# A change to a kernel

A Trainium2 kernel in Tile. Each change is traced through the code before it is run; then its result is given, and at the end why.

## The inputs

From the reference program:

~~~python
D_MODEL = 1024
BATCH = 1
SEQ = 1024
DEPTH = 2
DEC_BATCH = 1
DEC_SEQ = 512
PAST_LEN = 128
N_MIXERS = 2
HEAD_DIM = 64
E_MIX = D_MODEL
A_GROUPS = ((128, 1), (512, 4), (2048, 16))
N_GROUPS_A = len(A_GROUPS)
H_A = E_MIX // HEAD_DIM
BLK_A = 64
QKV_A = 3 * N_GROUPS_A * E_MIX
IN_A = QKV_A + E_MIX
H_B = E_MIX // HEAD_DIM
KV_B = 4
REP_B = H_B // KV_B
WIN_B = 128
BLK_B = 128
DQ_B = H_B * HEAD_DIM
DKV_B = KV_B * HEAD_DIM
IN_B = DQ_B + 2 * DKV_B + E_MIX
N_LAYERS_A = (DEPTH + 1) // 2
N_LAYERS_B = DEPTH // 2
DEEPNORM_ALPHA = (2.0 * DEPTH) ** 0.25
DEEPNORM_BETA = (8.0 * DEPTH) ** -0.25
LN_EPS = 1e-5
kernel_name = "hybrid_dilated_swa_gqa_encoder"
_drawn_inputs = setup_inputs
def setup_inputs(seed: int = 0) -> dict:
    key = jax.random.key(seed)
    ks = jax.random.split(key, 15)
    f32 = jnp.float32
    d_sc = D_MODEL ** -0.5
    e_sc = E_MIX ** -0.5
    return {
        "x_prompt": jax.random.normal(ks[0], (BATCH, SEQ, D_MODEL), f32),
        "x_sample": jax.random.normal(ks[1], (DEC_BATCH, DEC_SEQ, D_MODEL), f32),
        "c_prompt": jax.random.normal(ks[2], (BATCH, D_MODEL), f32),
        "c_sample": jax.random.normal(ks[3], (DEC_BATCH, D_MODEL), f32),
        "w_mod": jax.random.normal(ks[4], (DEPTH, D_MODEL, 3 * D_MODEL), f32) * (0.5 * d_sc),
        "b_mod": jax.random.normal(ks[5], (DEPTH, 3 * D_MODEL), f32) * 0.01,
        "ln_g": 1.0 + 0.02 * jax.random.normal(ks[6], (DEPTH, D_MODEL), f32),
        "ln_b": 0.02 * jax.random.normal(ks[7], (DEPTH, D_MODEL), f32),
        "w_in_a": jax.random.normal(ks[8], (N_LAYERS_A, D_MODEL, IN_A), f32) * d_sc,
        "w_out_a": jax.random.normal(ks[9], (N_LAYERS_A, E_MIX, D_MODEL), f32) * (e_sc * DEEPNORM_BETA),
        "w_in_b": jax.random.normal(ks[10], (N_LAYERS_B, D_MODEL, IN_B), f32) * d_sc,
        "w_out_b": jax.random.normal(ks[11], (N_LAYERS_B, E_MIX, D_MODEL), f32) * (e_sc * DEEPNORM_BETA),
        "sink_b": jax.random.normal(ks[12], (N_LAYERS_B, H_B), f32),
    }
def setup_inputs(seed=0):
    import zlib
    import numpy as np
    out = dict(_drawn_inputs(seed))
    spreads = {}
    factors = {'b_mod': 32.658, 'sink_b': 33.016}
    for name, (base, spread) in spreads.items():
        noise = np.random.default_rng([zlib.crc32(name.encode()), seed]).standard_normal(out[name].shape)
        drawn = base * np.exp(spread * noise) if base else spread * noise
        out[name] = __import__('jax').numpy.asarray(drawn.astype(out[name].dtype))
    for name, factor in factors.items():
        out[name] = (out[name] * factor).astype(out[name].dtype)
    return out
~~~

## The kernel

This version passes the check below. Parts that the changes do not touch are left out, as marked.

~~~python
from collections import deque
from contextlib import ExitStack
import numpy as np
import concourse.bass as bass
import concourse.tile as tile
from concourse import mybir
from concourse._compat import with_exitstack
F32 = mybir.dt.float32
F32R = mybir.dt.float32r
AF = mybir.ActivationFunctionType
ALU = mybir.AluOpType
D = 1024
NK = D // 128
NP = 8
NH = 16
DH = 64
ALPHA = 4.0 ** 0.25
EPS = 1e-5
SLOTS = 6
NSLAB = 45
EARLY = 4
HUGE = 8e30
SLOPES = [float(np.float32(2.0 ** (-8.0 * i / NH))) for i in range(1, NH + 1)]
def patterns():
    def fill(t, k, dil, reach):
        rel = np.abs(k[None, :] - t[:, None])
        return np.where((rel % dil == 0) & (rel <= reach), -8.0 * rel, -HUGE).astype(np.float32)
    out = []
    i = np.arange(128)
    for nr in (8, 4):
        for a in range(nr // 4):
            t = 4 * a + nr * i
            out.append(fill(t, np.concatenate([4 * c + nr * i for c in range(nr // 4)]), 4, 256))
            out.append(fill(t, t, 16, 1024))
    out.append(fill(i, np.arange(256) - 64, 1, 64))
    out.append(fill(i, np.arange(384) - 128, 1, 128))
    return np.ascontiguousarray(np.concatenate(out, axis=1))
P23 = {1024: 0, 512: 768}
PG1 = 1024
PB = 1280
class Slabs:
    def __init__(self, pool, n):
        self.pool, self.free, self.of, self.n = pool, deque(range(n)), {}, 0
        self.low = n
    def get(self, dtype=F32, shape=(128, 1024)):
        assert self.free, [t.name for _, t in self.of.values()]
        i = self.free.popleft()
        self.low = min(self.low, len(self.free))
        self.n += 1
        t = self.pool.tile(list(shape), dtype, tag=f"slab{i}", name=f"s{self.n}_{i}")
        self.of[id(t)] = (i, t)
        return t
    def put(self, *tiles):
        for t in tiles:
            i, _ = self.of.pop(id(t))
            self.free.append(i)
@with_exitstack
def trunk(ctx: ExitStack, tc: tile.TileContext, x_p, x_s, c_p, c_s, w_mod, b_mod, ln_g, ln_b,
          w_in_a, w_out_a, w_in_b, w_out_b, sink_b, pat_d, id_d, y_p, y_s):
    nc = tc.nc
    PSUM = bass.MemoryType.PSUM
    const = ctx.enter_context(tc.tile_pool(name="const", bufs=1))
    wk = ctx.enter_context(tc.tile_pool(name="wk", bufs=2))
    slab_pool = ctx.enter_context(tc.tile_pool(name="slabs", bufs=1))
    dram = ctx.enter_context(tc.tile_pool(name="scratch", bufs=1, space=bass.MemoryType.DRAM))
    pj = ctx.enter_context(tc.tile_pool(name="pj", bufs=2, space=PSUM))
    ps_s = ctx.enter_context(tc.tile_pool(name="ps_s", bufs=2, space=PSUM))
    ps_t = ctx.enter_context(tc.tile_pool(name="ps_t", bufs=3, space=PSUM))
    ps_o = ctx.enter_context(tc.tile_pool(name="ps_o", bufs=1, space=PSUM))
    slabs = Slabs(slab_pool, NSLAB)
    TOK = {"p": 1024, "s": 512}
    REQ = {"p": 0, "s": 1}
    x_in = {("p", 0): x_p[0], ("s", 0): x_s[0]}
    for r in "ps":
        x_in[r, 1] = dram.tile([TOK[r], D], F32, name=f"x1_{r}")
    y_out = {"p": y_p[0], "s": y_s[0]}
    g_d = {(r, l): dram.tile([NP, 128, TOK[r]], F32, name=f"g_{r}{l}") for r in "ps" for l in range(2)}
    gate_d = {(r, l): dram.tile([D], F32, name=f"gate_{r}{l}") for r in "ps" for l in range(2)}
    ident = const.tile([128, 128], F32, name="ident")
    pat = const.tile([128, 1024], F32, name="pat")
    mhalf = const.tile([128, 1], F32, name="mhalf")
    sinks = const.tile([128, NH], F32, name="sinks")
    ones = const.tile([128, 32], F32, name="ones")
    sc = const.tile([128, NK, 32], F32, name="sc")
    modT = [const.tile([128, 2, 24], F32, name=f"modT{l}") for l in range(2)]
    bT = [const.tile([128, 24], F32, name=f"bT{l}") for l in range(2)]
# ... lines 87 to 89 left out
    def slot():
        now[0] += 1
        due = [f for t, f in delayed if t <= now[0]]
        delayed[:] = [(t, f) for t, f in delayed if t > now[0]]
        for f in due:
            f()
        for q in list(queues):
            q.t += 1
            while q.left and q.done * q.slots < q.t * q.n:
                q.step()
            if not q.left:
                queues.remove(q)
    def after(n, f):
        delayed.append((now[0] + n, f))
    class Queue:
        def __init__(self, tasks, slots):
            self.left, self.n, self.slots, self.t, self.done = deque(tasks), len(tasks), slots, 0, 0
        def step(self):
            f = self.left.popleft()
            self.done += 1
            if f is not None:
                f()
    def spread(tasks, slots):
        q = Queue(tasks, slots)
        queues.append(q)
        return q
    def flush(q):
        while q.left:
            q.step()
        if q in queues:
            queues.remove(q)
    def drain():
        while delayed or queues:
            slot()
    turn = [0]
    def copy(out, in_):
        turn[0] ^= 1
        if turn[0]:
            nc.scalar.activation(out, in_, AF.Copy)
        else:
            nc.vector.tensor_copy(out, in_)
    def load_c():
        rows = slabs.get()
        crow = rows[0:16, 0:128]
        nc.sync.dma_start(crow[0:8], c_p[0].rearrange("(k p) -> k p", p=128))
        nc.sync.dma_start(crow[8:16], c_s[0].rearrange("(k p) -> k p", p=128))
        return rows
    def make_sc(rows):
        crow, th = rows[0:16, 0:128], rows[0:16, 128:256]
        nc.scalar.activation(th, crow, AF.Tanh, scale=0.5)
        nc.vector.scalar_tensor_tensor(th, th, 1.0, crow, ALU.add, ALU.mult)
        nc.vector.tensor_scalar(th, th, 0.5, None, ALU.mult)
        t = ps_t.tile([128, 512], F32, tag="t", name="t")
        nc.tensor.transpose(t[:, 0:16], th, ident[0:16, 0:16])
        nc.vector.memset(sc, 0.0)
        nc.vector.tensor_copy(sc[:, :, 0:2].rearrange("p k r -> p r k"),
                              t[:, 0:16].rearrange("p (r k) -> p r k", r=2))
    def load_b(l, rows):
        brow = rows[0:24, 256 + 128 * l:384 + 128 * l]
        nc.sync.dma_start(brow, b_mod[l].rearrange("(k p) -> k p", p=128))
        return brow
    def make_b(l, brow):
        t = ps_t.tile([128, 512], F32, tag="t", name="t")
        nc.tensor.transpose(t[:, 0:24], brow, ident[0:24, 0:24])
        nc.vector.tensor_copy(bT[l], t[:, 0:24])
        nc.vector.tensor_scalar(bT[l][:, 8:16], bT[l][:, 8:16], 1.0, None, ALU.add)
    def load_mod(l, third, k):
        t = slabs.get()
        nc.sync.dma_start(t, w_mod[l, k * 128:(k + 1) * 128, third * D:(third + 1) * D])
        return t
    def mod_mm(ts):
        a = ps_t.tile([128, 512], F32, tag="t", name="t")
# ... lines 162 to 171 left out
        m = wk.tile([128, 512], F32, tag="stg", name="modrow")
        nc.scalar.activation(m, a, AF.Copy)
        return m
    def mod_add(ts, acc, k, r, c):
        o, w = (t[:, c * 512:(c + 1) * 512] for t in (acc[r], ts[k]))
        if k:
            nc.vector.scalar_tensor_tensor(o, w, sc[:, k, r:r + 1], o, ALU.mult, ALU.add)
        else:
            nc.vector.tensor_scalar(o, w, sc[:, k, r:r + 1], None, ALU.mult)
        if (r, c) == (1, 1):
            slabs.put(ts[k])
    def mod_sum(acc):
        a = ps_t.tile([128, 512], F32, tag="t", name="t")
        for c in range(2):
            for r in range(2):
                g = 2 * c + r
                nc.tensor.matmul(a[32 * g:32 * g + 32, :], lhsT=ones, rhs=acc[r][:, c * 512:(c + 1) * 512],
                                 start=True, stop=True, tile_position=(0, 32 * g))
        slabs.put(*acc)
        m = wk.tile([128, 512], F32, tag="stg", name="modrow")
        nc.scalar.activation(m, a, AF.Copy)
        return m
    def mod_tr(l, third, m, parts=2):
        t = ps_t.tile([128, 4, 128], F32, tag="t", name="t")
        for cb in range(4):
            nc.tensor.transpose(t[:, cb, :], m[:, cb * 128:(cb + 1) * 128], ident)
        u = wk.tile([128, 4, 128], F32, tag="stg", name="modcol")
# ... lines 199 to 211 left out
    U = {}
    def u_alloc(r, l, h=None):
        if h is None:
            for part in range(2):
                for k in range(NK):
                    U[r, l, part, k] = slabs.get(F32R)
        else:
            for k in range(NK):
                U[r, l, h, k] = slabs.get(F32R, (128, 2, 512))
    def u_free(r, l, hs=range(2)):
        for h in hs:
            for k in range(NK):
                if (r, l, h, k) in U:
                    slabs.put(U.pop((r, l, h, k)))
    def u_cols(r, l, k, part, c0, n):
        if (r, l) == ("p", 0):
            t = U[r, l, part, k]
        else:
            t = U[r, l, c0 // 512, k][:, part]
            c0 %= 512
        return t[:, c0:c0 + n]
    turn2 = [0]
    def u_split(r, l, k, s, c0, n):
        hi, lo = (u_cols(r, l, k, part, c0, n) for part in range(2))
        nc.scalar.activation(hi, s, AF.Copy)
        turn2[0] ^= 1
        (nc.vector if l == 0 and turn2[0] else nc.gpsimd).tensor_tensor(lo, s, hi.bitcast(F32), ALU.subtract)
    def u_make(r, l, h, k, xs, b0=0):
        n = len(xs)
        t = ps_t.tile([128, 4, 128], F32, tag="t", name="t")
        for b in range(n):
            nc.tensor.transpose(t[:, b, :], xs[b][:, k * 128:(k + 1) * 128], ident)
        s = wk.tile([128, 512], F32, tag="stg", name="ustg")[:, :128 * n]
        m = modT[l][:, REQ[r], :]
        nc.scalar.activation(s, t[:, :n].rearrange("p b t -> p (b t)"), AF.Identity,
                             bias=m[:, k:k + 1], scale=m[:, 8 + k:9 + k])
        u_split(r, l, k, s, 512 * h + 128 * b0, 128 * n)
    def load_x(r, l, h, b0=0, n=4):
        xs = []
        for b in range(b0, b0 + n):
            t = slabs.get()
            if l == 0:
                rows = x_in[r, 0].rearrange("(m r) c -> r m c", m=128)[4 * h + b]
            else:
                rows = x_in[r, l][h * 512 + b * 128:h * 512 + b * 128 + 128, :]
            nc.sync.dma_start(t, rows)
            xs.append(t)
        return xs
    plan = []
    loads = []
    def chunk(srcs, groups, pre=None, post=None, deep=0, keep=None, how="pool"):
        plan.append((range(len(loads), len(loads) + len(srcs)), groups, pre, post, deep, keep))
        loads.extend((src, how) for src in srcs)
    raw_t, w_t, ahead = {}, {}, [0, 0]
    early, first_st = {}, {}
    def w_load():
        i = ahead[0]
        if i < len(loads):
            ahead[0] += 1
            src, _ = loads[i]
            k = src[0][2].shape[0] // 128
            t = slabs.get(F32, (128, k, D // k))
            for o, n, ap in src:
                nc.sync.dma_start(t[:, :, o:o + n], ap.rearrange("(k p) c -> p k c", p=128))
            raw_t[i] = t
    depth = [2]
    def w_fetch():
        while ahead[0] < min(ahead[1] + depth[0], len(loads)):
            w_load()
    def w_split():
        i = ahead[1]
        if i < len(loads):
            ahead[1] += 1
            t = raw_t.pop(i)
# ... lines 286 to 303 left out
    def run_plan():
        for i, (tiles, groups, pre, post, deep, keep) in enumerate(plan):
# ... lines 306 to 310 left out
            if keep is not None:
                keep.extend(ws)
            live = len(ws)
            most = 1 + deep + max(live, len(plan[i + 1][0]) if i + 1 < len(plan) else 0)
            for gi, (rows, ncol, operands, evac) in enumerate(groups):
                a = pj.tile([128, 512], F32, tag="a", name="a")[:rows, :ncol]
                per = 4 if ncol == 512 else 8
                for n, (lhsT, rhs) in enumerate(operands(ws)):
                    nc.tensor.matmul(a, lhsT=lhsT, rhs=rhs, start=(n == 0), stop=(n == 3 * NK - 1))
                    if n % per == per - 1 and n < 3 * NK - 1:
                        slot()
                        if n in (7, 15) and live + len(w_t) < most:
                            w_split()
                evac(a)
# ... lines 325 to 330 left out
    def proj(r, l, h, evac, done=None):
        def operands(ws):
            for k in range(NK):
                hi, lo = (w[:, k, :] for w in ws[0])
                u = [u_cols(r, l, k, part, 512 * h, 512) for part in range(2)]
                yield from ((hi, u[0]), (hi, u[1]), (lo, u[0]))
                if done:
                    done(k)
        return 128, 512, operands, evac
    def proj_v(r, l, c0, evac):
        def operands(ws):
            for k in range(NK):
                hi, lo = (w[:, k % 4, :] for w in ws[k // 4])
                u = [u_cols(r, l, k, part, c0, 128) for part in range(2)]
                yield from ((u[0], hi), (u[1], hi), (u[0], lo))
        return 128, 256, operands, evac
    def cols(ap):
        return [[(0, 128, ap)]]
    class Step:
        pass
    def att_a(s):
        ss = []
        nm = wk.tile([128, 2], F32, tag="nm", name="nm", bufs=4)
        s.P = []
        ts = [ps_s.tile([128, 384], F32, tag="s", name="s") for _ in range(2)]
        s.scores(ts)
        for h, t in enumerate(ts):
            p = wk.tile([128, 384], F32, tag="P", name="P", bufs=4)
            nc.vector.tensor_tensor_reduce(
                out=p[:, :s.n], in0=t[:, :s.n], in1=s.bias(h), op0=ALU.add, op1=ALU.max,
                scale=0.125, scalar=-3e38, accum_out=s.st[:, s.b, h, 0:1])
            s.P.append(p)
        nc.vector.tensor_scalar(nm, s.st[:, s.b, :, 0], -1.0, None, ALU.mult)
        for h in range(2):
            p = s.P[h]
            nc.scalar.activation(p[:, :s.n], p[:, :s.n], AF.Exp, bias=nm[:, h:h + 1],
                                 accum_out=s.st[:, s.b, h, 1:2])
    def att_b(s):
        if s.first:
            s.pair.PT = [wk.tile([128, 6, 128], F32, tag="PT", name="PT", bufs=4) for _ in range(2)]
        for h in range(2):
            t = ps_t.tile([128, 4, 128], F32, tag="t", name="t")
            pt = s.pair.PT[h][:, 0 if s.first else 3:]
            for i, (c0, n, r0, *_) in enumerate(s.keys):
                nc.tensor.transpose(t[0:r0 + n, i, :], s.P[h][:, c0 - r0:c0 + n], ident)
            i = 0
            while i < len(s.keys):
                _, n, r0, *_ = s.keys[i]
                j = i + 1
                while n == 128 and j < len(s.keys) and s.keys[j][1] == 128:
                    j += 1
                if h == 0:
                    nc.scalar.activation(pt[r0:r0 + n, i:j], t[r0:r0 + n, i:j], AF.Copy)
                else:
                    nc.vector.tensor_copy(pt[r0:r0 + n, i:j], t[r0:r0 + n, i:j])
                i = j
    def att_c(pair):
        o = ps_o.tile([128, 256], F32, tag="o", name="o")
        a, b = pair.steps
        at = {k[4]: i for i, k in enumerate(b.keys)}
        both = [(i, at[k[4]]) for i, k in enumerate(a.keys) if k[4] in at]
        ops = [(a.keys[i], slice(i, 4 + j, 3 + j - i), slice(0, 256)) for i, j in both]
        for n, s in enumerate(pair.steps):
            ops += [(k, slice(3 * n + i, 3 * n + i + 1), slice(128 * n, 128 * n + 128)) for i, k in enumerate(s.keys)
                    if i not in [x[n] for x in both]]
        fresh = [True, True]
        for m, ((_, n, r0, v, _), blocks, cs) in enumerate(ops):
            steps = range(cs.start // 128, cs.stop // 128)
            stop = not any(both or o2[2] == cs for o2 in ops[m + 1:])
            for h in range(2):
                nc.tensor.matmul(o[64 * h:64 * h + 64, cs], lhsT=v(h)[r0:r0 + n, :],
                                 rhs=pair.PT[h][r0:r0 + n, blocks, :], start=fresh[steps[0]], stop=stop)
            for x in steps:
                fresh[x] = False
        out = a.into.rearrange("p (b q) -> p b q", q=128)[:, a.b:b.b + 1:b.b - a.b]
        copy(out, o.rearrange("p (b q) -> p b q", q=128))
    class Pair:
        pass
    def pipeline(steps):
        tasks = []
        n = len(steps)
        for i, s in enumerate(steps):
            s.first = i % 2 == 0
            if s.first:
                s.pair = Pair()
                s.pair.steps = steps[i:i + 2]
            else:
                s.pair = steps[i - 1].pair
        for i in range(n + 3):
            if 2 <= i < n + 2:
                tasks.append(lambda s=steps[i - 2]: att_b(s))
            if i < n:
                tasks.append(lambda s=steps[i]: att_a(s))
            elif i < n + 2:
                tasks.append(None)
            if i >= 4 and i % 2 == 0:
                tasks.append(lambda s=steps[i - 4]: att_c(s.pair))
        return tasks + [None]
    def load_pat(c0, n, o=0):
        nc.sync.dma_start(pat[:, o:o + n], pat_d[:, c0:c0 + n])
    def bias_tile(h, c0, n, tag, bufs):
        t = wk.tile([128, n], F32, tag=tag, name=tag, bufs=bufs)
        nc.gpsimd.tensor_scalar(t, pat[:, c0:c0 + n], SLOPES[h], 1.0, ALU.mult, ALU.mult)
        return t
    class Pack:
        def __init__(self, S, names, dtype):
            per = 1024 // S
            self.tiles = [slabs.get(dtype, (128, per, S)) for _ in range(-(-len(names) // per))]
            self.a = {m: self.tiles[i // per][:, i % per] for i, m in enumerate(names)}
        def __getitem__(self, m):
            return self.a[m]
        def free(self):
            slabs.put(*self.tiles)
    ST = ["Q0", "Q1", "KK0", "KK1", "KL0", "KL1"]
    def perm(ap, S):
        return ap.rearrange("p (r m) -> p m r", m=128)
    def nat(ap, nr):
        return ap.rearrange("p (m r) -> p m r", r=nr)
    def half_view(ap, S, h, sort):
        if sort:
            return nat(ap, S // 128).rearrange("p m r -> p r m")[:, 4 * h:4 * h + 4], (
                lambda a: a.rearrange("p (r m) -> p r m", m=128))
        return ap[:, 512 * h:512 * h + 512], (lambda a: a)
    def stack_q(a, pk, S, h, sort):
        w, f = zip(*(half_view(pk[f"Q{e}"], S, h, sort) for e in range(2)))
        me = [slice(64 * e, 64 * e + 64) for e in range(2)]
        for e in range(2):
            nc.scalar.activation(w[e][me[e]], f[e](a[me[e]]), AF.Copy)
        for e in range(2):
            nc.vector.tensor_tensor(w[e][me[1 - e]], f[e](a[me[e]]), w[e][me[e]].bitcast(F32), ALU.subtract)
    def stack_k(a, pk, S, h, sort):
        w, f = zip(*(half_view(pk[f"KK{e}"], S, h, sort) for e in range(2)))
        wl, _ = zip(*(half_view(pk[f"KL{e}"], S, h, sort) for e in range(2)))
        me = [slice(64 * e, 64 * e + 64) for e in range(2)]
        for e in range(2):
            nc.scalar.activation(w[e][me[e]], f[e](a[me[e]]), AF.Copy)
        for e in range(2):
            nc.vector.tensor_tensor(wl[e][me[e]], f[e](a[me[e]]), w[e][me[e]].bitcast(F32), ALU.subtract)
        if h == S // 512 - 1:
            def double(m):
                for e in range(2):
                    nc.sync.dma_start(pk[f"{m}{e}"][me[1 - e]].bitcast(F32), pk[f"{m}{e}"][me[e]].bitcast(F32))
            after(2, lambda: double("KK"))
            after(4, lambda: double("KL"))
    def plain(a, dst, S, h, sort):
        w, f = half_view(dst, S, h, sort)
        copy(w, f(a))
    def stacked_scores(t, q, kk, kl):
        nc.tensor.matmul(t, lhsT=q, rhs=kk, start=True, stop=False)
        nc.tensor.matmul(t, lhsT=q, rhs=kl, start=False, stop=True)
    def plain_scores(t, q, k, h, q0, k0, n):
        r = slice(64 * h, 64 * h + 64)
        nc.tensor.matmul(t, lhsT=q[r, q0:q0 + 128], rhs=k[r, k0:k0 + n], start=True, stop=True)
    def silu_z(a, dst, S, h, sort):
        th = wk.tile([128, 512], F32, tag="stg", name="th")
        nc.scalar.activation(th, a, AF.Tanh, scale=0.5)
        w, f = half_view(dst, S, h, sort)
        nc.vector.scalar_tensor_tensor(w, f(th), 1.0, f(a), ALU.add, ALU.mult)
    def v_chunks(vt, v, chunks):
        t = ps_t.tile([128, 4, 128], F32, tag="t", name="t")
# ... lines 491 to 493 left out
        i = 0
        while i < len(chunks):
            s, r0, _, m = chunks[i]
            j = i + 1
            while m == 128 and j < len(chunks) and chunks[j][3] == 128 and chunks[j][0] == chunks[j - 1][0] + 1:
                j += 1
            e = chunks[j - 1][0] + 1
            copy(v[r0:r0 + m, s:e], t[r0:r0 + m, s - s0:e - s0])
            i = j
    def v1_group(st, S, h):
        def evac(a):
            if S == 512:
                st["VT"] = wk.tile([128, 512], F32, tag="stg", name="vt")
# ... lines 507 to 509 left out
            w, f = half_view(vt, S, h, True)
            copy(w, f(a))
            if h == S // 512 - 1:
                v = st["V1"].rearrange("p (s c) -> p s c", c=128)
                nb = S // 128
                ch = [(0, 64, S - 64, 64), (0, 0, 0, 64)] + [(s, 0, 128 * s - 64, 128) for s in range(1, nb)]
                parts = [[c for c in ch if c[0] // 4 == i] for i in range(nb // 4)]
                for i, c in enumerate(parts):
                    def f(c=c, last=(i == len(parts) - 1)):
                        v_chunks(vt, v, c)
                        if last and S == 1024:
                            slabs.put(vt)
                    after(3 + 2 * i, f)
        return evac
    def v23_group(st, S, b):
        def evac(a):
            if S == 512:
                copy(st["pp"].tiles[2][:, :, 128 * b:128 * b + 128], a.rearrange("p (g c) -> p g c", g=2))
            else:
                for i, m in enumerate(("V4", "V16")):
                    turn[0] ^= i
                    copy(st[m][:, 128 * b:128 * b + 128], a[:, 128 * i:128 * i + 128])
        return evac
    def steps_23(p, r, st):
        S = TOK[r]
        nb = S // 128
        out = []
        for b in (0, 4, 1, 5, 2, 6, 3, 7) if nb == 8 else range(nb):
# ... lines 538 to 541 left out
            def vv(t, i):
                return lambda h: t[:, i, 64 * h:64 * h + 64]
            if S == 1024:
                r4, a = b % 4, b // 4
                s.n = 384
                s.keys = [(0, 128, 0, vv(v4, r4), r4), (128, 128, 0, vv(v4, r4 + 4), r4 + 4),
                          (256, 128, 0, vv(v16, b), 16 + b)]
                def keys(t, r4=r4):
                    return t.rearrange("p (a r m) -> p r a m", a=2, r=4)[:, r4]
                def scores(ts, b=b, keys=keys):
                    pk = st["pk4"]
                    for h, t in enumerate(ts):
                        stacked_scores(t[:, 0:256], pk[f"Q{h}"][:, 128 * b:128 * b + 128],
                                       keys(pk[f"KK{h}"]), keys(pk[f"KL{h}"]))
                    for h, t in enumerate(ts):
                        plain_scores(t[:, 256:384], st["Q16"], st["K16"], h, 128 * b, 128 * b, 128)
                s.bias = lambda h, a=a: st["bias23"][h][:, 384 * a:384 * a + 384]
            else:
                s.n = 256
                s.keys = [(0, 128, 0, vv(v4, b), b), (128, 128, 0, vv(v16, b), 16 + b)]
                def scores(ts, b=b):
                    for i, m in enumerate(("4", "16")):
                        for h, t in enumerate(ts):
                            plain_scores(t[:, 128 * i:128 * i + 128], st["Q" + m], st["K" + m], h,
                                         128 * b, 128 * b, 128)
                s.bias = lambda h: st["bias23"][h]
            s.scores = scores
            s.into = st["O23"]
            out.append(s)
        return out
    def steps_1(p, r, st):
        S = TOK[r]
        nb = S // 128
        v = st["V1"].rearrange("p (s c) -> p s c", c=128)
        def vv(i):
            return lambda h: v[:, i, 64 * h:64 * h + 64]
        out = []
        for b in range(nb):
# ... lines 580 to 582 left out
            s.n = k1 - k0
            s.keys = []
            c = 0
            for i in (b, b + 1):
                if i == 0:
                    s.keys.append((c, 64, 0, vv(0), i))
                    c += 64
                elif i == nb:
                    s.keys.append((c, 64, 64, vv(0), i))
                    c += 64
                else:
                    s.keys.append((c, 128, 0, vv(i), i))
                    c += 128
            off = k0 - (128 * b - 64)
            s.bias = lambda h, off=off, n=s.n: st["bias1"][h][:, off:off + n]
            def scores(ts, b=b, k0=k0, n=s.n, pk=st["pk1"]):
                for h, t in enumerate(ts):
                    stacked_scores(t[:, :n], pk[f"Q{h}"][:, 128 * b:128 * b + 128],
                                   pk[f"KK{h}"][:, k0:k0 + n], pk[f"KL{h}"][:, k0:k0 + n])
            s.scores = scores
            s.into = st["O1"]
            out.append(s)
        return out
    st_d = {r: [dram.tile([TOK[r], 4], F32, name=f"st_{r}{p}") for p in range(NP)] for r in "ps"}
    f_d = {(r, l): [dram.tile([(4 if l == 0 else 2) * TOK[r] // 128, 128], F32, name=f"f_{r}{l}_{p}")
                    for p in range(NP)] for r in "ps" for l in range(2)}
    def exchange(p, r, st):
        nb = TOK[r] // 128
        nc.sync.dma_start(st_d[r][p].rearrange("(m r) s -> m r s", r=nb), st["st23"].rearrange("q b h s -> q b (h s)"))
        st["st23n"] = wk.tile([128, nb, 2, 2], F32, tag="st23n", name="st23n")
        nc.sync.dma_start(st["st23n"].rearrange("q b h s -> q b (h s)"),
                          st_d[r][p].rearrange("(b q) s -> q b s", q=128))
    def merge_tasks(p, r, l, st, use=None):
        S = TOK[r]
        nb = S // 128
        nf = 2 if l == 0 else 1
        def m1():
            a = st["st1"]
            M = wk.tile([128, nb, 2], F32, tag="M", name="M", bufs=1)
            st["dd"] = wk.tile([128, 2, nb, 2], F32, tag="dd", name="dd", bufs=1)
            if l == 0:
                other = st["st23n"][:, :, :, 0]
            else:
                other = sinks[:, 2 * p:2 * p + 2].unsqueeze(1).to_broadcast([128, nb, 2])
            nc.vector.tensor_tensor(M, a[:, :, :, 0], other, ALU.max)
            nc.vector.tensor_tensor(st["dd"][:, 0], a[:, :, :, 0], M, ALU.subtract)
            nc.vector.tensor_tensor(st["dd"][:, 1], other, M, ALU.subtract)
            nc.scalar.activation(st["dd"], st["dd"], AF.Exp)
        def m2():
            dd = st["dd"]
            t = wk.tile([128, 2, nb, 2], F32, tag="tt", name="tt", bufs=1)
# ... lines 634 to 640 left out
            f = wk.tile([128, nf, 2, nb], F32, tag="f", name="f", bufs=1)
# ... lines 642 to 645 left out
        def m3():
            n = nf * 2 * nb
            t = ps_t.tile([128, 512], F32, tag="t", name="t")
            nc.tensor.transpose(t[0:n, 0:128], st["f"].rearrange("p f h b -> p (f h b)"), ident)
            ft = wk.tile([128, 512], F32, tag="stg", name="ft")[:, 0:128]
# ... lines 651 to 659 left out
        def m4():
            F = st["F"]
            if l == 0:
                nc.gpsimd.tensor_tensor(st["O1"], st["O1"], F["F0"], ALU.mult)
                nc.vector.tensor_tensor(nat(F["F1"], nb), perm(st["O23"], S), nat(F["F1"], nb), ALU.mult)
            else:
                (nc.vector if use else nc.gpsimd).tensor_tensor(st["O1"], st["O1"], F["F0"], ALU.mult)
        def m5():
            o = st["O1"]
            if l == 0:
                nc.vector.tensor_tensor(o, o, st["F"]["F1"], ALU.add)
            nc.vector.tensor_tensor(o, o, st["Z"], ALU.mult)
            if use:
                use(o)
            nc.sync.dma_start(g_d[r, l][p], o)
            st["F"].free()
            st["OZ"].free()
        return [m1, None, None, m2, None, None, m3, None, None, None, None, m4, None, m5]
    def layer_a(r, half=None, done=None, use=None):
        S = TOK[r]
# ... lines 680 to 683 left out
        for p in range(NP):
            st = {}
            def wcols(g, t, p=p):
                c = g * 3072 + t * 1024 + p * 128
                return w[:, c:c + 128]
            def alloc23(st=st, p=p):
# ... lines 690 to 697 left out
                def bias():
                    if p == 0:
                        load_pat(P23[S], n)
                    st["bias23"] = [bias_tile(2 * p + h, 0, n, "bias", 2) for h in range(2)]
                if S == 512 and p == 0:
                    after(20, bias)
                else:
                    bias()
                st["st23"] = wk.tile([128, nb, 2, 2], F32, tag="st23", name="st23")
                st["st1"] = wk.tile([128, nb, 2, 2], F32, tag="st1", name="st1", bufs=3)
            def begin1(st=st, p=p):
                st["OZ"] = Pack(S, ["O23", "O1", "Z", "V1"], F32)
                for m in st["OZ"].a:
                    st[m] = st["OZ"][m]
                st["pk1"] = Pack(S, ST, F32R)
                if p == 0 and r == "s":
                    load_pat(PG1, 256, 768)
                st["bias1"] = [bias_tile(2 * p + h, 768, 256, "bias1", 2) for h in range(2)]
                st["q23"] = spread([None] + pipeline(steps_23(p, r, st)), 4 * SLOTS * len(halves) - 2)
            def end1(st=st, p=p):
                flush(st["q23"])
                exchange(p, r, st)
                if S == 1024:
                    st["pk4"].free()
                st["pp"].free()
                tasks = [None] + pipeline(steps_1(p, r, st)) + [st["pk1"].free] + merge_tasks(p, r, 0, st)
                if r == "p" and p == NP - 1:
                    spread(tasks[:-14] + merge_tasks(p, r, 0, st, use), 36)
                else:
                    spread(tasks, 6 * SLOTS * len(halves) - 2)
            def ev(kind, h, st=st, p=p):
                if kind == "q4":
# ... lines 730 to 746 left out
                return v1_group(st, S, h)
            early_p = r == "s" and p == 0
            if early_p:
                first_st["st"] = st
            def kinds(*seq):
                for kind, src in seq:
                    end = p == NP - 1 and kind == "z"
                    chunk(cols(src), [proj(r, 0, h, ev(kind, h), done if end and h == len(halves) - 1 else None) for h in halves],
                          pre={"V1": begin1, "q4": alloc23 if early_p else None}.get(kind),
                          post=end1 if kind == "z" else None, deep=-4 if end and r == "p" else 2 if early_p and kind[1:] in ("4", "16") else int(S == 512 and p < 4),
                          how="act" if r == "s" and (p or kind == "q4") else "pool")
            v4, v16 = wcols(1, 2), wcols(2, 2)
            seq = [("q4", wcols(1, 0)), ("k4", wcols(1, 1)), ("q16", wcols(2, 0)), ("k16", wcols(2, 1))]
# ... lines 760 to 769 left out
    def layer_b(r, half=None, done=None, use=None):
        S = TOK[r]
# ... lines 772 to 776 left out
        def alloc_kv():
            kv["k"] = Pack(S, [f"{m}{g}" for g in range(4) for m in ("KK", "KL")], F32R)
            kv["vt"] = [slabs.get() for _ in halves]
        def k_evac(c, h):
            def f(a):
                cols = slice(512 * h, 512 * h + 512)
                hi, lo = ([kv["k"][f"{m}{2 * c + e}"][:, cols] for e in range(2)] for m in ("KK", "KL"))
                me = [slice(64 * e, 64 * e + 64) for e in range(2)]
                for e in range(2):
                    for rows in (me[e], me[1 - e]):
                        nc.scalar.activation(hi[e][rows], a[me[e]], AF.Copy)
                for e in range(2):
                    for rows in (me[e], me[1 - e]):
                        nc.vector.tensor_tensor(lo[e][rows], a[me[e]], hi[e][me[e]].bitcast(F32), ALU.subtract)
            return f
        def v_at(i, g):
            t, o = kv["vt"][i // 4], (i % 4) * 256 + g * 64
            return t[:, o:o + 64]
        def v_evac(i):
            return lambda a: copy(kv["vt"][i // 4][:, (i % 4) * 256:(i % 4) * 256 + 256], a)
        for c in range(2):
            chunk(cols(w[:, 1024 + c * 128:1152 + c * 128]), [proj(r, 1, h, k_evac(c, h)) for h in halves],
                  pre=alloc_kv if c == 0 else None, how="fast" if r == "s" else "pool", deep=int(r == "s"))
        chunk([[(0, 256, w[k:k + 512, 1280:1536])] for k in (0, 512)],
              [proj_v(r, 1, 128 * i, v_evac(i)) for i in range(nb)], how="fast" if r == "s" else "pool")
        def steps(p, st):
            g = p // 2
            out = []
            for b in range(nb):
# ... lines 806 to 809 left out
                def vv(i):
                    return lambda h: v_at(i, g)
                s.keys = [(128 * (i - i0), 128, 0, vv(i), i) for i in range(i0, i1)]
                off = 128 * (i0 - (b - 1))
                s.bias = lambda h, off=off, n=s.n: st["bias"][:, h, off:off + n]
                def scores(ts, b=b, k0=128 * i0, n=s.n):
                    for h, t in enumerate(ts):
                        stacked_scores(t[:, :n], st["q"][f"Q{h}"][:, 128 * b:128 * b + 128],
                                       kv["k"][f"KK{g}"][:, k0:k0 + n], kv["k"][f"KL{g}"][:, k0:k0 + n])
                s.scores = scores
                s.into = st["O1"]
                out.append(s)
            return out
        for p in range(NP):
            st = {}
            def alloc(st=st, p=p):
                st["q"] = Pack(S, ["Q0", "Q1"], F32R)
                st["OZ"] = Pack(S, ["O1", "Z"], F32)
                st["O1"], st["Z"] = st["OZ"]["O1"], st["OZ"]["Z"]
                st["st1"] = wk.tile([128, nb, 2, 2], F32, tag="st1", name="st1", bufs=3)
                if p == 0 and r == "s":
                    load_pat(PB, 384)
                st["bias"] = wk.tile([128, 2, 384], F32, tag="bias", name="bias")
                for h in range(2):
                    nc.gpsimd.tensor_scalar(st["bias"][:, h], pat[:, 0:384], SLOPES[2 * p + h], 1.0,
                                            ALU.mult, ALU.mult)
            def begin(st=st, p=p):
                if "q" in last:
                    flush(last["q"])
                def done():
                    st["q"].free()
                    if p == NP - 1:
                        kv["k"].free()
                        slabs.put(*kv["vt"])
                tasks = [None] + pipeline(steps(p, st)) + [done]
                soon = r == "p" and p == NP - 1
                m = merge_tasks(p, r, 1, st, use if soon else None)
                n = 2 * SLOTS * len(halves)
                if soon:
                    last["q"] = spread(tasks, 22)
                    spread([None] * 23 + m, 23 + len(m))
                else:
                    last["q"] = spread(tasks, n - 1)
                    last["m"] = spread([None] * n + m, int(n + len(m)))
            chunk(cols(w[:, p * 128:p * 128 + 128]),
                  [proj(r, 1, h, (lambda a, h=h, st=st: stack_q(a, st["q"], S, h, False))) for h in halves],
                  pre=alloc)
            chunk(cols(w[:, 1536 + p * 128:1664 + p * 128]),
                  [proj(r, 1, h, (lambda a, h=h, st=st, p=p: (silu_z(a, st["Z"], S, h, False), half(p, h) if half else None)),
                        done if p == NP - 1 and h == len(halves) - 1 else None) for h in halves],
                  post=begin, deep=-4 if p == NP - 1 and r == "p" else 0)
        return last
    ROW = {}
    def load_row(name, ap):
        ROW[name] = slabs.get()
        nc.sync.dma_start(ROW[name], ap.partition_broadcast(128))
    def free_rows(*names):
        slabs.put(*(ROW.pop(n) for n in names))
    class Block:
        def __init__(self, r, l, b):
            self.r, self.l, self.b = r, l, b
            self.t = slice(128 * b, 128 * b + 128)
        def load(self, k0=0, k1=NP):
            if k0 == 0:
                self.raw = slabs.get(F32, (128, NK, 128))
            nc.sync.dma_start(self.raw[:, k0:k1], g_d[self.r, self.l][k0:k1, :, self.t].rearrange("k p t -> p k t"))
        def load_x(self):
            self.x = slabs.get()
            nc.sync.dma_start(self.x, x_in[self.r, self.l][self.t, :])
        def alloc(self):
            self.hi, self.lo = (slabs.get(F32R, (128, NK, 128)) for _ in range(2))
        def split(self, k1=NP):
            if k1 == NP:
                self.alloc()
            hi, lo, raw = self.hi[:, :k1], self.lo[:, :k1], self.raw[:, :k1]
            nc.scalar.activation(hi, raw, AF.Copy)
            nc.vector.tensor_tensor(lo, raw, hi.bitcast(F32), ALU.subtract)
            slabs.put(self.raw)
        def split_last(self, o):
            hi, lo, s = self.hi[:, NP - 1], self.lo[:, NP - 1], o[:, self.t]
            nc.scalar.activation(hi, s, AF.Copy)
            nc.vector.tensor_tensor(lo, s, hi.bitcast(F32), ALU.subtract)
        def group(self, W, c, then):
            def operands(_):
                for k in range(NK):
                    hi, lo = (w[:, k % 2, :] for w in W[4 * c + k // 2])
                    yield from ((self.hi[:, k, :], hi), (self.lo[:, k, :], hi), (self.hi[:, k, :], lo))
                if c == 1:
                    slabs.put(self.hi, self.lo)
            def evac(a):
                y = wk.tile([128, 512], F32, tag="stg", name="ystg")
                cs = slice(512 * c, 512 * c + 512)
                x = self.x[:, cs]
                if c == 0:
                    self.s6 = wk.tile([128, 2, 6], F32, tag="s6", name="s6", bufs=4)
                nc.vector.tensor_tensor(y, a, ROW["gate" + self.r][:, cs], ALU.mult)
                nc.vector.scalar_tensor_tensor(x, x, ALPHA, y, ALU.mult, ALU.add)
                nc.vector.bn_stats(self.s6[:, c], x)
                if c == 1:
                    then()
            return 128, 512, operands, evac
        def stat(self):
            P = nc.gpsimd
            self.mv = mv = wk.tile([128, 2], F32, tag="mv", name="mv", bufs=4)
            self.nm = nm = wk.tile([128, 1], F32, tag="nmr", name="nmr", bufs=4)
            nc.vector.bn_aggr(mv, self.s6)
            P.tensor_scalar(nm, mv[:, 0:1], -1.0, 1.0, ALU.mult, ALU.mult)
            P.tensor_scalar(mv[:, 1:2], mv[:, 1:2], EPS, None, ALU.add)
            P.tensor_tensor(mv[:, 1:2], mv[:, 1:2], mhalf, ALU.pow)
            P.tensor_tensor(nm, nm, mv[:, 1:2], ALU.mult)
        def norm(self, cs=slice(0, D)):
            x = self.x[:, cs]
            nc.scalar.activation(x, x, AF.Identity, bias=self.nm, scale=self.mv[:, 1:2])
        def scale(self, engine, cs=slice(0, D)):
            x = self.x[:, cs]
            engine.tensor_tensor(x, x, ROW["g"][:, cs], ALU.mult)
        def shift(self, engine, cs=slice(0, D)):
            x = self.x[:, cs]
            engine.tensor_tensor(x, x, ROW["b"][:, cs], ALU.add)
            out = y_out[self.r] if self.l else x_in[self.r, 1]
            nc.sync.dma_start(out[self.t, cs], x)
        def free(self):
            slabs.put(self.x)
        def finish(self):
            V, P = nc.vector, nc.gpsimd
            e = (V, P) if self.b % 2 else (P, V)
            keep = (self.r, self.l) == ("s", 0)
            return [self.stat, None, None, None, self.norm, None, lambda: self.scale(e[0]), None, None,
                    lambda: self.shift(e[1])] + ([] if keep else [self.free])
        def finish_last(self):
            V, P = nc.vector, nc.gpsimd
            self.stat()
            parts = [slice(0, 512), slice(512, 1024)]
            for cs in parts:
                self.norm(cs)
            for cs in parts:
                self.scale(V, cs)
                self.shift(V, cs)
            self.free()
    def out_layer(l, first, p0):
        w = (w_out_a if l == 0 else w_out_b)[0]
        W = []
        blocks = first + [Block("s", l, b) for b in (2, 3)] + [p0] + [Block("p", l, b) for b in range(1, 8)]
        n = len(blocks)
        def ahead_of(j):
            def f():
                if j + 1 < n:
                    after(2, blocks[j + 1].load_x)
                    after(5, (lambda: p0.split(NP - 1)) if blocks[j + 1] is p0 else blocks[j + 1].split)
                if j + 2 < n:
                    k = blocks[j + 2]
                    if k is p0:
                        after(6, lambda: k.load(0, NP - 1))
                        after(9, k.alloc)
                        after(11, lambda: load_row("gatep", gate_d["p", l]))
                    else:
                        after(8, k.load)
            return f
        def then(j):
            def f():
                k = blocks[j]
                if l == 1 and j == n - 1:
                    k.finish_last()
                    return
                t = k.finish()
                if j == n - 1:
                    t.append(lambda: free_rows("g", "b", "gatep"))
                if l == 0 and j == 3:
                    t += [None, lambda: u_alloc("s", 1, 0)]
                    t += [lambda c=c: u_make("s", 1, 0, c, [b.x for b in blocks[:4]]) for c in range(NK)]
                    t.append(lambda: [b.free() for b in blocks[:4]])
                t = [None] * (8 if j == 0 else 1) + t
                spread(t, len(t))
                if j == 3:
                    free_rows("gates")
            return f
        def tiles(c):
            return [[(0, 512, w[256 * i:256 * i + 256, 512 * c:512 * c + 512])] for i in range(4)]
        def begin():
            after(1, blocks[1].load_x)
            after(8, blocks[2].load)
        def second():
            ahead_of(1)()
            after(11, lambda: load_row("g", ln_g[l]))
            after(11, lambda: load_row("b", ln_b[l]))
        chunk(tiles(0), [blocks[j].group(W, 0, then(j)) for j in range(2)], pre=begin, keep=W, deep=3)
        chunk(tiles(1), [blocks[j].group(W, 1, then(j)) for j in range(2)], pre=second, keep=W, deep=-1)
# ... lines 997 to 999 left out
    with tc.manual_schedule():
        def bg_mod(l, third):
            box = {"t": []}
            tasks = [lambda: box.update(acc=[slabs.get(), slabs.get()])]
            for k in range(NK + 2):
                if k < NK:
                    tasks.append(lambda k=k: box["t"].append(load_mod(l, third, k)))
                if k > 1:
                    tasks += [lambda k=k, r=r, c=c: mod_add(box["t"], box["acc"], k - 2, r, c)
                              for r in range(2) for c in range(2)]
            return tasks + [lambda: box.update(m=mod_sum(box["acc"])), lambda: mod_tr(l, third, box["m"], 1)]
        def bg_u(l, h):
            box = {}
            tasks = [lambda: u_alloc("p", l, None if l == 0 else h)] if (l, h) != (0, 1) else []
            for b in (0, 2):
                tasks += [lambda b=b: box.update(x=load_x("p", l, h, b, 2)), None, None, None]
                tasks += [lambda k=k, b=b: u_make("p", l, h, k, box["x"], b) for k in range(NK)]
                tasks.append(lambda: slabs.put(*box["x"]))
            return tasks
        def start_bg():
            nc.sync.dma_start(sinks, sink_b[0].partition_broadcast(128))
            spread([None] * 3 + bg_mod(0, 2) + bg_mod(1, 0) + bg_mod(1, 1) + bg_mod(1, 2)
                   + bg_u(0, 0) + bg_u(0, 1), 360)
        p0 = [Block("p", l, 0) for l in range(2)]
        first = [[Block("s", l, b) for b in range(2)] for l in range(2)]
        def last_half(l):
            def f(p, h):
                if p == NP - 1 and h == 0:
                    depth[0] = 2
                    if l == 1:
                        u_free("p", l, [0])
                        w_fetch()
                    first[l][0].load()
            return f
        def last_k(l):
            a, b = first[l]
            tasks = {1: (w_split, b.load), 2: (w_split,), 4: (a.split, w_split),
                     6: (b.split, w_split, a.load_x, lambda: load_row("gates", gate_d["s", l]))}
            def f(k):
                for part in range(2):
                    if ("p", l, part, k) in U and (l == 0 or part == 1):
                        slabs.put(U.pop(("p", l, part, k)))
                for t in tasks.get(k, ()):
                    t()
            return f
# ... lines 1045 to 1053 left out
        def hook(i, f):
            tiles, groups, old, *rest = plan[i]
            plan[i] = (tiles, groups, (lambda: (f(), old() if old else None)), *rest)
# ... lines 1057 to 1061 left out
        def early_bias(tiles, m):
            box = {}
            def acc(k0):
                if k0 == 0:
                    for i in tiles:
                        box[i] = wk.tile([128, 128], F32, tag="acc", name="acc")
# ... lines 1068 to 1076 left out
            def add():
                t = ps_t.tile([128, 512], F32, tag="t", name="t")
                for n, i in enumerate(tiles):
                    nc.tensor.matmul(t[:, n:n + 1], lhsT=box[i], rhs=ones[:, 0:1], start=True, stop=True)
                c = wk.tile([128, 2], F32, tag="col", name="col")
                nc.vector.tensor_copy(c, t[:, 0:2])
                for n, i in enumerate(tiles):
                    d = first_st["st"][("Q4", "K4", "Q16", "K16")[i]]
                    nc.vector.tensor_scalar(d, d, c[:, n:n + 1], None, ALU.add)
            return [lambda k=k: acc(k) for k in range(0, NK, 2)] + [None] * 3 + [add]
        def u_scaled(k, t, m, u):
            hi, lo = u[:, 0], u[:, 1]
            nc.scalar.activation(hi, t, AF.Copy, scale=m[:, 8 + k:9 + k])
            nc.vector.scalar_tensor_tensor(lo, t, m[:, 8 + k:9 + k], hi.bitcast(F32), ALU.mult, ALU.subtract)
        def u_whole(k, t, m, u):
            hi, lo = u[:, 0], u[:, 1]
            if k % 2:
                nc.vector.tensor_scalar(t, t, m[:, 8 + k:9 + k], m[:, k:k + 1], ALU.mult, ALU.add)
                nc.vector.tensor_copy(hi, t)
                nc.vector.tensor_tensor(lo, t, hi.bitcast(F32), ALU.subtract)
            else:
                nc.scalar.activation(t, t, AF.Identity, bias=m[:, k:k + 1], scale=m[:, 8 + k:9 + k])
                nc.scalar.activation(hi, t, AF.Copy)
                nc.gpsimd.tensor_tensor(lo, t, hi.bitcast(F32), ALU.subtract)
# ... lines 1101 to 1114 left out
        for k in range(NK):
            t = ps_t.tile([128, 4, 128], F32, tag="t", name="t")
# ... lines 1117 to 1134 left out
        def whole():
            for k in range(NK):
                new.append(slabs.get(F32R, (128, 2, 512)))
                u_whole(k, xk[k], m, new[k])
            slabs.put(*xT)
        def swap():
            for k in range(NK):
                slabs.put(U["s", 0, 0, k])
                U["s", 0, 0, k] = new[k]
        def shift():
            box["m"] = mod_mm(mods[1])
# ... lines 1146 to 1155 left out
_INS = ["x_prompt", "x_sample", "c_prompt", "c_sample", "w_mod", "b_mod", "ln_g", "ln_b",
        "w_in_a", "w_out_a", "w_in_b", "w_out_b", "sink_b"]
_OUTS = [((1, 1024, 1024), "float32"), ((1, 512, 1024), "float32")]
def kernel(**inputs):
# ... lines 1160 to 1168 left out
    for name, a in host:
        arrays[f"in_{name}_dram"] = a
        args.append(nc.dram_tensor(f"in_{name}_dram", a.shape, _mybir.dt.from_np(a.dtype), kind="ExternalInput").ap())
    for i, (shape, dtype) in enumerate(_OUTS):
        dt = _mybir.dt.from_np(_np.dtype(dtype))
        args.append(nc.dram_tensor(f"out_{i}_dram", shape, dt, kind="ExternalOutput").ap())
# ... lines 1175 to 1179 left out
~~~

## The check

Each version is built for the chip and then run in the instruction-level simulator with its race detector on. The run must end, and the outputs must be finite and agree with the reference within bounds. A version can fail by a data race, a semaphore race, a deadlock, NaN or inf, wrong values, a read of memory that it has not written, or a refusal by the build. The simulator fills memory that was never written with NaN and refuses most reads of bytes that still belong to an earlier tile. Tile gives a tile its slot at its first write; tiles of one tag take their slots in the order in which the code first writes them, while other ready work may be reordered; a deadlock over slots is found when the kernel is built.

## Change 1, to the kernel above

~~~diff
--- before.py
+++ after.py
@@ -384,8 +384,19 @@
                 else:
                     nc.vector.tensor_copy(pt[r0:r0 + n, i:j], t[r0:r0 + n, i:j])
                 i = j
-    def att_c(pair):
-        o = ps_o.tile([128, 256], F32, tag="o", name="o")
+    def att_c(pairs):
+        m = len(pairs)
+        o = ps_o.tile([128, 512], F32, tag="o", name="o")[:, :256 * m]
+        for i, pair in enumerate(pairs):
+            values(pair, o[:, 256 * i:256 * i + 256])
+        a, b = pairs[0].steps
+        if b.b == a.b + 1:
+            out = a.into[:, 128 * a.b:128 * a.b + 256 * m]
+        else:
+            out = a.into.rearrange("p (j i q) -> p i j q", j=2, q=128)[:, a.b:a.b + m]
+            o = o.rearrange("p (i j q) -> p i j q", i=m, j=2)
+        copy(out, o)
+    def values(pair, o):
         a, b = pair.steps
         at = {k[4]: i for i, k in enumerate(b.keys)}
         both = [(i, at[k[4]]) for i, k in enumerate(a.keys) if k[4] in at]
@@ -402,13 +413,12 @@
                                  rhs=pair.PT[h][r0:r0 + n, blocks, :], start=fresh[steps[0]], stop=stop)
             for x in steps:
                 fresh[x] = False
-        out = a.into.rearrange("p (b q) -> p b q", q=128)[:, a.b:b.b + 1:b.b - a.b]
-        copy(out, o.rearrange("p (b q) -> p b q", q=128))
     class Pair:
         pass
     def pipeline(steps):
         tasks = []
         n = len(steps)
+        m = 2 if n == 4 and steps[0].keys[0][1] == 64 else 4
         for i, s in enumerate(steps):
             s.first = i % 2 == 0
             if s.first:
@@ -417,14 +427,14 @@
             else:
                 s.pair = steps[i - 1].pair
         for i in range(n + 3):
+            if i >= 2 + m and (i - 2) % m == 0:
+                tasks.append(lambda q=[s.pair for s in steps[i - 2 - m:i - 2:2]]: att_c(q))
             if 2 <= i < n + 2:
                 tasks.append(lambda s=steps[i - 2]: att_b(s))
             if i < n:
                 tasks.append(lambda s=steps[i]: att_a(s))
             elif i < n + 2:
                 tasks.append(None)
-            if i >= 4 and i % 2 == 0:
-                tasks.append(lambda s=steps[i - 4]: att_c(s.pair))
         return tasks + [None]
     def load_pat(c0, n, o=0):
         nc.sync.dma_start(pat[:, o:o + n], pat_d[:, c0:c0 + n])
~~~

### Trace

1. The hunks, in order.
- Hunk 1: `att_c` takes a list of pairs. Tag "o" in `ps_o` (bufs=1) grows from [128, 256] to [128, 512] fp32, sliced to `256 * m` columns. It calls `values` per pair, then issues one `copy` into `a.into` through one of two views.
- Hunk 2: the per-pair copy leaves the matmul body, now named `values`.
- Hunk 3a: new `m` in `pipeline`, 2 or 4 steps per `att_c`.
- Hunk 3b: the `att_c` task moves from the end of trip i to the front, ahead of `att_b`, under `i >= 2 + m and (i - 2) % m == 0`. Tag "PT" (bufs=4) is affected by the new timing.

2. PSUM space. [128, 512] fp32 is 2048 bytes per partition, one bank. The old 1024-byte tile was padded to a bank. Banks: pj 2 + ps_s 2 + ps_t 3 + ps_o 1 = 8, unchanged. Every matmul output lies inside that bank.

3. Value of `m` per caller.
- `steps_23`: first key has length 128, so m=4 for n=8 and n=4.
- `steps_1`: at b=0, i=0 gives `(c, 64, 0, vv(0), i)`, so S=512 has m=2 and S=1024 (n=8) has m=4.
- layer_b `steps`: all keys 128, m=4.
The heads of these loops are partly left out; `s.b` is taken as the loop's b, as the old copy used it.

4. Is every pair evacuated? i runs to n+2.
- n=8, m=4: i=6 takes `steps[0:4:2]`, pairs 0 and 1; i=10 takes `steps[4:8:2]`, pairs 2 and 3.
- n=4, m=4: i=6 takes pairs 0 and 1.
- n=4, m=2: i=4 takes `steps[0:2:2]`, i=6 takes `steps[2:4:2]`.
`att_b(steps[j])` is at trip j+2. At the front of i=6 the last one issued is step 3 (trip 5), the last that pairs 0 and 1 need. At i=10 it is step 7 (trip 9); for m=2, i=4 follows step 1 (trip 3). All PT columns are written first. `q=[...]` is evaluated in trip i, when the earlier steps already hold `.pair`.

5. Does PT run out of slots? Each pair takes 2 tiles of 4. n=8: pair 0 at trip 2, pair 1 at trip 4, four live. Pair 2 is first written by `att_b(steps[4])` in trip 6, and `att_c` now stands ahead of it in that trip, so the readers of pairs 0 and 1 are issued earlier. Pair 3 at trip 8 makes four again, released at trip 10. One pipeline alone fits exactly, with no spare.

6. Do two pipelines overlap on PT? A fifth tile written ahead of the holders' `att_c` would wait on matmuls that sit behind it.
- layer_b: `flush(last["q"])` in `begin` ends the previous pipeline first.
- layer_a: `end1` does `flush(st["q23"])` before spreading the `steps_1` queue. That queue is not flushed before the next `begin1`, so counts decide. Chunks after "z": q4, k4, q16, k16 and a V chunk before V1 at least; the uses of `seq` and the end of `run_plan` are left out. SLOTS=6 agrees with 5 printed `slot()` calls (n=3, 7, 11, 15, 19) plus one presumably unseen.
- S=1024: old pipeline 8+8+2+4+1 = 23 tasks, new 21. Queue 1+21+1+14 = 37 over 70 slots. The last `att_c` is task 21, near slot 39; before it was task 23 of 39, near slot 40.
- S=512, m=2: pipeline 13 tasks as before, queue 29 over 34 slots, last `att_c` task 13, near slot 15.
Four q/k chunks of 12 slots (S=1024) give 48 > 39; of 6 slots give 24 > 15. The `steps_1` pipeline has ended before `begin1` spreads the next one.
- The reverse inside one p: q23 starts at `begin1`, and `steps_1` only after its flush.
- s to p: the next pipeline again needs its q/k chunks first. After the final `spread(..., 36)`, out_layer follows, with no PT.
The unseen lines leave some doubt, but the last PT release comes no later than before.

7. Written-bits: does pair 1's `start=True` spoil pair 0's result in the same bank? The Trainium skill's page "PSUM — Partial Sum Buffer" states that a first matmul clears the bits over the bank for the quadrants written, not the data, and that matmuls start and complete in program order. All of pair 0's matmuls are issued in `values` before pair 1's. Pair 0's columns 0:256 keep their data and no later matmul adds to them.

8. Inside `values`, with shared keys: the first op covers `slice(0, 256)` of the pair's half with start for h=0 (partitions 0:64) and h=1 (64:128); both `fresh` entries go False and the rest accumulate. Without shared keys (`steps_23`, S=512: ids 0, 16 and 1, 17): step 0 starts on columns 0:128 and adds its second key, then step 1 starts on 128:256. Each group closes before the next start, so all 256 columns of each half are overwritten first. `fresh` is rebuilt per call, and `m` in its loop is local to `values`.

9. Output views.
- Adjacent steps (`steps_1`, layer_b, `steps_23` at S=512): `a.b` = 0 gives columns 0:512, `a.b` = 4 gives 512:1024. Pairs (0,1),(2,3) occupy o columns 0:256 and 256:512, block order 0..3. With one pair, `a.b` = 0 gives 0:256 and 2 gives 256:512. Both sides are 2-D with equal width.
- `steps_23`, S=1024: order 0,4,1,5,2,6,3,7, so `b.b` = 4 ≠ 1. `"p (j i q) -> p i j q", j=2, q=128` gives i=4, block 4j+i. First call `[:, 0:2]`: pair i holds blocks i and i+4, matching o's `(i j q)` with i=2, j=2. Second call: `pairs[0]` is steps 4, 5, `a.b` = 2, `[:, 2:4]`: blocks 2, 6, 3, 7. Shapes [128, 2, 2, 128] on both sides; o is contiguous, out has three free dims with steps 128, 512, 1. The printed `m1` already runs `activation` on the 4-D tile `dd`; the strided case is the untested operand, and every step stays within the partition row.

10. Engines and order. `copy` reads PSUM on ScalarE or VectorE and writes fp32 SBUF, both legal. One engine reads the bank, once, after both pairs; the next "o" tile waits for that release under bufs=1. Fewer `copy` calls shift `turn`, which only swaps engines. Tile generates the semaphores, and the removed copy's waits pass to the new one. O23 readers (`m4`) follow `flush(st["q23"])`; O1 readers follow in the same queue, or in layer_b after `[None] * n` with n = 24 against 23 slots, 12 against 11, and 23 against 22. `tasks[:-14]` still strips the 14 merge tasks. Slab frees move by about a slot, and the `after(3 + 2 * i, f)` V1 writes belong to `steps_1`, spread only after the z chunk.

11. Weighing. No certain fault was found. Possible ones: a PT slot deadlock if unseen pacing overlaps pipelines, then a refusal of the 4-D copy. The riskiest new access is the write of pair 2's PT tiles with all four slots held, closed by `if i >= 2 + m and (i - 2) % m == 0` standing ahead of `att_b` in trip 6. The version is expected to pass.

Verdict before the run: it passes the check (chance of passing: 80 in 100).

### Result

The version passed the check. It also gave the right result on a Trainium2 chip.

## Why change 1 passed

A near version failed with a data race:

~~~text
PsumBankConflict: PSUM bank conflict (core 0): PE WRITE(o_1231) and the earlier PE WRITE(o_1231) both use PSUM bank 7, partitions 0-31, and nothing orders them: the earlier instruction is PE instruction #559 and engine PE is only synchronized with PE instructions through #540. PSUM collision: two Tensor Engine matmuls from different row tiles (stationary operands at SBUF partitions 0 and 64, tiling mode 64x64) write the same PSUM bank quadrant (partitions 0-63 and 0-63) without ordering. The PE array runs different row tiles of one tiling mode concurrently; on trn2 this is NRT error 1004 (PSUM_COLLISION) at 4 or more fp32 columns per matmul and silently wrong sums at 1-2 columns.
[cut]
~~~

From that version to this one:

~~~diff
--- before.py
+++ after.py
@@ -385,14 +385,15 @@
                     nc.vector.tensor_copy(pt[r0:r0 + n, i:j], t[r0:r0 + n, i:j])
                 i = j
-    def att_c(quad):
-        o = ps_o.tile([128, 512], F32, tag="o", name="o")
-        for at, pair in zip((0, 256), quad):
-            values(pair, o[:, at:at + 256])
-        a, b = quad[0].steps
+    def att_c(pairs):
+        m = len(pairs)
+        o = ps_o.tile([128, 512], F32, tag="o", name="o")[:, :256 * m]
+        for i, pair in enumerate(pairs):
+            values(pair, o[:, 256 * i:256 * i + 256])
+        a, b = pairs[0].steps
         if b.b == a.b + 1:
-            out = a.into[:, 128 * a.b:128 * a.b + 512]
+            out = a.into[:, 128 * a.b:128 * a.b + 256 * m]
         else:
-            out = a.into.rearrange("p (j i q) -> p i j q", j=2, q=128)[:, a.b:a.b + 2]
-            o = o.rearrange("p (i j q) -> p i j q", i=2, j=2)
+            out = a.into.rearrange("p (j i q) -> p i j q", j=2, q=128)[:, a.b:a.b + m]
+            o = o.rearrange("p (i j q) -> p i j q", i=m, j=2)
         copy(out, o)
     def values(pair, o):
@@ -418,4 +419,5 @@
         tasks = []
         n = len(steps)
+        m = 2 if n == 4 and steps[0].keys[0][1] == 64 else 4
         for i, s in enumerate(steps):
             s.first = i % 2 == 0
@@ -426,6 +428,6 @@
                 s.pair = steps[i - 1].pair
         for i in range(n + 3):
-            if i >= 6 and i % 4 == 2:
-                tasks.append(lambda q=[steps[i - 6].pair, steps[i - 4].pair]: att_c(q))
+            if i >= 2 + m and (i - 2) % m == 0:
+                tasks.append(lambda q=[s.pair for s in steps[i - 2 - m:i - 2:2]]: att_c(q))
             if 2 <= i < n + 2:
                 tasks.append(lambda s=steps[i - 2]: att_b(s))
~~~

The rule comes from the Trainium skill's page "PSUM — Partial Sum Buffer", and the message agrees with it: matmuls from different row tiles of one tiling mode must not write one bank quadrant at the same time, and queue order does not separate them.

`steps_1` has two 64-row keys: `(c, 64, 0, vv(0), i)` in the first step and `(c, 64, 64, vv(0), i)` in the last. In `values`, `lhsT=v(h)[r0:r0 + n, :]` then starts at SBUF partition 0 or 64, and both write `o[64 * h:64 * h + 64, cs]`, partitions 0-63 for h=0.

The near version always passed two pairs to `att_c`. At S=512, n=4, steps 0 and 3 wrote one "o" tile in one bank. Their columns, 0:128 and 384:512, are disjoint, which does not help. `o_1231` is such a tile: no other printed writer of "o" has a 64-row operand, and the repair changes the calls of `att_c` only in this case. The near version on a chip: not run.

`m = 2 if n == 4 and steps[0].keys[0][1] == 64 else 4` closes this. `att_c` runs at i=4 and i=6, each with its own tile. With bufs=1 in `ps_o`, the second tile waits for the first `copy`, which waits for the first pair's matmuls. At n=8, steps 0 and 7 fall in the calls at i=6 and i=10. The original kernel was protected by one tile per pair.

The trace in hindsight. The trace reached the outcome without the deciding cause. Step 3 computed m=2 for `steps_1` at S=512 and never asked why. Step 7 cleared two pairs in one bank on written-bits and program order alone, which does not cover row tiles. Step 10 stated the protecting wait, "the next "o" tile waits for that release", without tying it to the 64-row keys. Step 11 ranked PT slots as the riskiest access; the near version's fault was the row-tile conflict.

Step 1 puts the new `m` line in hunk 3; it stands in the second hunk. Step 6, "near slot 39": task 21 runs once 20·70 < 37·t, at slot 38.

Step 6 rested on left-out `seq` and `run_plan` lines, step 3 on an assumed `s.b`. The result settles these doubts and step 11's second one: there is no PT deadlock, the values are right, and the strided copy builds.

To carry over. When a change packs the matmuls of more steps into one PSUM tile, list each matmul's `lhsT` start partition and row count. Two different row tiles of one tiling mode writing the same bank quadrant need a real wait or an explicit drain between them, such as the wait of a separate tile released by its reader; disjoint columns and queue order do not suffice.
